# Two-layer trunk of differential attention, gated convolution and feed-forward blocks with normalization

A Trainium2 kernel in Tile, and a series of changes to it. Each change is traced through the code, then its result is given.

The kernel carries 1024 tokens of width 1024 through an attention and a convolution mixer, each followed by a gated feed-forward block. Matrix operands are split into high and low parts and multiplied on the Tensor engine in the three `PASSES`, while the Scalar, Vector and GpSimd engines split, evacuate and combine. Each feed-forward block runs 22 `pair_steps` units. Layer 0 stores its results in `phd` for `down_steps`; layer 1 combines pairs of units in `finish` and stores seven slices per pair in `phs` for `down_pair_steps`. Tiles share a fixed number of slots per tag (five for `s2`, three for `s4`, one for `xn`), tracked accesses supply the waits, and the lists `pending` and `stores` postpone some work to a later unit.

## The inputs

The reference program's inputs, by name, type and shape:

~~~text
x: float32 [1, 1024, 1024]
norm_mix_g: float32 [2, 1024]
norm_ffn_g: float32 [2, 1024]
ab_w_in: float32 [1, 1024, 2560]
ab_w_out: float32 [1, 1024, 1024]
diff_lq1: float32 [1, 64]
diff_lk1: float32 [1, 64]
diff_lq2: float32 [1, 64]
diff_lk2: float32 [1, 64]
diff_subln_g: float32 [1, 128]
sg_ln_g: float32 [1, 512]
sg_ln_b: float32 [1, 512]
sg_w: float32 [1, 4, 128, 128]
sg_b: float32 [1, 4, 128]
conv_w_in: float32 [1, 1024, 2048]
conv_b_in: float32 [1, 2048]
conv_dw_w: float32 [1, 31, 1024]
conv_dw_b: float32 [1, 1024]
conv_ln_g: float32 [1, 1024]
conv_ln_b: float32 [1, 1024]
conv_w_out: float32 [1, 1024, 1024]
conv_b_out: float32 [1, 1024]
ffn_w_up: float32 [2, 1024, 5632]
ffn_dw_w: float32 [2, 3, 5632]
ffn_dw_b: float32 [2, 5632]
ffn_w_down: float32 [2, 2816, 1024]
final_norm_g: float32 [1024]
~~~

## The kernel

This version passes the check below. Parts that the changes do not touch are left out, as marked.

~~~python
from contextlib import ExitStack
import numpy as np
import concourse.bass as bass
import concourse.tile as tile
from concourse import mybir
from concourse._compat import with_exitstack
from concourse.masks import make_identity
F32 = mybir.dt.float32
F32R = mybir.dt.float32r
I32 = mybir.dt.int32
BF16 = mybir.dt.bfloat16
AF = mybir.ActivationFunctionType
ALU = mybir.AluOpType
AX = mybir.AxisListType
PSUM = bass.MemoryType.PSUM
DRAM = bass.MemoryType.DRAM
P = 128
S = 1024
D = 1024
NT = S // P
DT = D // P
CH = 512
NCH = S // CH
TPC = CH // P
EPS = 1e-6
HID = 2816
HT = HID // P
CW = 31
PAD = CW - 1
NEG = -1e30
LAMBDA_INIT = 0.2
ROOT_K = 1.0 / (16 * 1.000313 ** 2)
ROOT_MAGIC = float(0x1FBB4F2E)
COL_ENGINES = ((("act", "dve"),) * 2, (("act", "pool"),) * 2)
DOWN_ENGINES = (("act", "pool"), ("act", "pool"))
POOL_TAPS = 7
WRAW = 4
WHL = 8
ROWS = 4
AHEAD0, AHEAD1 = (4, 5), (9, 3, 4)
HH = HT // 2
AHEAD = 5
SLOT = {1: 0, 7: 1, 2: 2, 4: 3, 5: 4, 6: 5, 3: 6}
DP = HT // 2
DEPTH = 3
S2 = 5
S4 = 3
YB = 12
@with_exitstack
def trunk_kernel(ctx: ExitStack, tc: tile.TileContext, x, norm_mix_g, norm_ffn_g, ab_w_in, ab_w_out,
# ... lines 51 to 53 left out
    nc = tc.nc
    pin = tc.keep_in_program_order
    x_in = x[0]
    out_v = out[0]
    const = ctx.enter_context(tc.tile_pool(name="const", bufs=1))
    big = ctx.enter_context(tc.tile_pool(name="big", bufs=2))
    xpool = ctx.enter_context(tc.tile_pool(name="xpool", bufs=2))
    wraw = ctx.enter_context(tc.tile_pool(name="wraw", bufs=WRAW))
    whl = ctx.enter_context(tc.tile_pool(name="whl", bufs=WHL))
    small = ctx.enter_context(tc.tile_pool(name="small", bufs=3))
    wk = ctx.enter_context(tc.tile_pool(name="wk", bufs=1))
    dram = ctx.enter_context(tc.tile_pool(name="dram", bufs=1, space=DRAM))
    psp = {}
    def open_psum(wide):
# ... lines 68 to 70 left out
        for name, n in (("ps2", wide), ("pa", 2), ("pm", 6 - 2 * wide)):
            psp[name] = psp["ctx"].enter_context(tc.tile_pool(name=f"{name}{wide}", bufs=n, space=PSUM))
    open_psum(1)
    ctx.callback(lambda: psp["ctx"].close())
    def bank():
        return psp["pm"].tile([P, 512], F32, tag="pm", name="bank")
    def sbank():
        return psp["pa"].tile([P, 512], F32, tag="pa", name="sbank")
    def bank2():
        return psp["ps2"].tile([P, 1024], F32, tag="ps2", name="bank2")
    def s2(shape, dt=F32):
        return wk.tile(shape, dt, tag="s2", name="s2", bufs=S2)
    def s4(shape, dt=F32):
        return wk.tile(shape, dt, tag="s4", name="s4", bufs=S4)
    def run(steps):
        for f in steps:
            f()
    def interleave(main, shadow, start=0.0, end=1.0):
        n, k = len(main), 0
        for i, f in enumerate(main):
            f()
            frac = ((i + 1) / n - start) / (end - start)
            while k < len(shadow) and frac > 0 and k < frac * len(shadow):
                shadow[k]()
                k += 1
        run(shadow[k:])
    def spread(steps, n):
        return [g for f in steps for g in [f] + [lambda: None] * (n - 1)]
    ident = const.tile([P, P], F32, name="ident")
    make_identity(nc, ident)
    identr = const.tile([P, P], F32R, name="identr")
    nc.vector.tensor_copy(out=identr, in_=ident)
    def rows_to_cols(dst, loads):
        n = sum(c for _, c in loads)
        st = wk.tile([P, P], F32, tag="rtc", name="rtc", bufs=3)
        r = 0
        for ap, c in loads:
            nc.sync.dma_start(out=st[r:r + c, :], in_=ap)
            r += c
        ps = sbank()
        nc.tensor.transpose(ps[:, :n], st[:n, :], ident[:n, :n])
        nc.vector.tensor_copy(out=dst, in_=ps[:, :n])
    def split_hi_lo(raw, hl_hi, hl_lo, hi_eng="act", lo_eng="pool"):
        if hi_eng == "act":
            nc.scalar.copy(out=hl_hi, in_=raw)
        else:
            nc.vector.tensor_copy(out=hl_hi, in_=raw)
        eng = nc.gpsimd if lo_eng == "pool" else nc.vector
        eng.tensor_sub(out=hl_lo, in0=raw, in1=hl_hi.bitcast(F32))
    def stream(load, engines=(("act", "pool"), ("act", "pool"))):
        raw = wraw.tile([P, 1024], F32, tag="raw", name="raw")
        load(raw)
        halves = []
        for h in range(2):
            hl = whl.tile([P, 2, 512], F32R, tag="whl", name="hl")
            split_hi_lo(raw[:, h * 512:(h + 1) * 512], hl[:, 0, :], hl[:, 1, :], *engines[h])
            halves.append(hl)
        return halves
    PASSES = ((0, 0), (0, 1), (1, 0))
    def load_gain(ap):
        g = wk.tile([P, D], F32, tag="gain", name="gain", bufs=1)
        nc.sync.dma_start(out=g, in_=ap.partition_broadcast(P))
        return g
    def rstd_of(ss, scale, n, tag, out=None):
        v = [small.tile([P, n], F32, tag=f"{tag}v{i}", name="v") for i in range(2)]
        for vi, k in zip(v, (ROOT_K, 0.25)):
            nc.vector.tensor_scalar(out=vi, in0=ss, scalar1=scale * k, scalar2=EPS * k, op0=ALU.mult, op1=ALU.add)
        y = small.tile([P, n], F32, tag=tag + "y", name="y")
        nc.vector.tensor_scalar(out=y.bitcast(I32), in0=v[0].bitcast(I32), scalar1=0.5, scalar2=ROOT_MAGIC,
                                op0=ALU.mult, op1=ALU.add)
        q = small.tile([P, n], F32, tag=tag + "q", name="q")
# ... lines 142 to 153 left out
    def rms_tile(xt, gain, junk, out=None):
        ss = small.tile([P, 1], F32, tag="ss", name="ss")
        nc.scalar.activation(out=junk, in_=xt.rearrange("p (j c) -> p j c", c=P), func=AF.Square, accum_out=ss)
        r = rstd_of(ss, 1.0 / D, 1, "n")
        if out is None:
            out = wk.tile([P, D], F32, tag="xn", name="xn", bufs=1)
        nc.vector.scalar_tensor_tensor(out=out, in0=xt, scalar=r, in1=gain, op0=ALU.mult, op1=ALU.mult)
        return out
    def new_big():
        return big.tile([P, 2, DT, CH], F32R, tag="big", name="big")
    def tok(t):
        return slice((t % TPC) * P, (t % TPC + 1) * P)
# ... lines 166 to 184 left out
    def norm_steps(c, src, gain_ap, dst, in_place=False, hb=None, spill=None):
        def f(t):
            xt = src(t)
            if t % TPC == 0:
                dst["gain"] = load_gain(gain_ap)
                dst[c] = new_big()
            junk = dst[c][:, 0, :, tok(t)]
            if spill is not None:
                nc.sync.dma_start(out=spill[0][t * P:(t + 1) * P, :], in_=xt)
            xn = rms_tile(xt, dst["gain"], junk, xt if in_place else None)
            if spill is not None:
                nc.sync.dma_start(out=spill[1][t * P:(t + 1) * P, :], in_=xn)
            transpose_split(xn, dst[c], t, hb)
        return [lambda t=t: f(t) for t in range(c * TPC, (c + 1) * TPC)]
# ... lines 199 to 202 left out
    def col_steps(load, hT, ts, fin, early=False):
        units = []
        def f(t):
            if t is None or not units:
                units_of()
            if t is None:
                return
            late = [delayed.pop(0)] if len(delayed) >= DEPTH else []
            mm(t, late)
# ... lines 212 to 214 left out
        def mm(t, late):
            ps = bank()
            n = 0
            for d in range(DT):
                for sa, sw in PASSES:
                    nc.tensor.matmul(ps, lhsT=hT[t // TPC][:, sa, d, tok(t)], rhs=units[d][:, sw, :],
                                     start=(n == 0), stop=(n == 3 * DT - 1))
                    n += 1
            run(late)
            after = fin(ps, t)
            if after:
                delayed.append(after)
        steps = [lambda t=t: f(t) for t in ts]
        return [lambda: f(None)] + steps if early else steps
    def plain_cols(w, c0):
        def f(raw, dp):
            nc.sync.dma_start(out=raw.rearrange("p (two c) -> p two c", two=2),
                              in_=w[dp * 256:(dp + 1) * 256, c0:c0 + 512].rearrange("(two p) c -> p two c", p=P))
        return f
    def two_cols(w, c0, c1):
        def f(raw, dp):
            rv = raw.rearrange("p (two c) -> p two c", two=2)
            for i, c in enumerate((c0, c1)):
                nc.sync.dma_start(out=rv[:, :, i * 256:(i + 1) * 256],
                                  in_=w[dp * 256:(dp + 1) * 256, c:c + 256].rearrange("(two p) c -> p two c", p=P))
# ... lines 240 to 254 left out
    def xtile(t):
        return xr[t // TPC][:, t % TPC, :]
    og = dram.tile([S, D], F32, name="og")
    vd = dram.tile([S, 512], F32, name="vd")
    kd = dram.tile([P, 8, S], F32, name="kd")
    qd = dram.tile([P, 8, 2, S], F32, name="qd")
    xd = [dram.tile([S, D], F32, name=f"xd{l}") for l in range(2)]
    phd = dram.tile([P, HT, 2, S], F32, name="phd")
    pcd = dram.tile([P, HT, 2, CH], F32, name="pcd")
    phs = dram.tile([P, 7, HH, CH], F32, name="phs")
    xnd = dram.tile([S, D], F32, name="xnd")
    M = ExitStack()
    mp = M.enter_context(tc.tile_pool(name="mix", bufs=1))
    hT0 = {}
    def x_load(t):
        xt = mp.tile([P, D], F32, tag="e", name="xt", bufs=3)
# ... lines 271 to 285 left out
    def qk_fin(hp):
        def f(ps, t):
            psv = ps.rearrange("p (a m c) -> p a m c", a=2, c=64)
            tab = mp.tile([P, 2, 2, 64], F32, tag="tab", name="tab", bufs=1)
# ... lines 290 to 298 left out
            nc.vector.tensor_add(out=t1, in0=t1, in1=t2)
            rq = s4([P, 4, 3, 64], F32R)
            rk = mp.tile([P, 4, 2, 64], F32R, tag="held", name="held", bufs=DEPTH + 1)
            for r, a in ((rq, 0), (rk, 1)):
                split_hi_lo(t1[:, a], r[:, :, 0, :], r[:, :, 1, :])
            nc.scalar.copy(out=rq[:, :, 2, :], in_=t1[:, 0])
            def second():
                qab = s4([P, 4, 2, P])
                for g in range(2):
                    pq = bank()
# ... lines 309 to 315 left out
                kst = mp.tile([P, 4, P], F32, tag="sec", name="sec", bufs=1)
# ... lines 317 to 324 left out
    def att_steps(c, h):
        st = {}
        nk = (c + 1) * CH
        def load():
            flush()
            qk = xpool.tile([P, 4096], F32R, tag="x16", name="qk")
# ... lines 331 to 335 left out
            for u in range(c + 1):
                vh = mp.tile([P, TPC, P], F32, tag="vh", name="vh", bufs=2)
                nc.sync.dma_start(out=vh, in_=vd[u * CH:(u + 1) * CH, h * P:(h + 1) * P].rearrange("(t p) e -> p t e", p=P))
                st["v"].append(vh)
            st["o"] = mp.tile([P, TPC, P], F32, tag="o4", name="o4", bufs=1)
            st["ss"] = small.tile([P, TPC], F32, tag="ss4", name="ss4")
        def unit(i):
# ... lines 343 to 346 left out
            L = (i + 1) * P
# ... lines 348 to 350 left out
            sm = small.tile([P, 2], F32, tag="sm", name="sm")
            nm = small.tile([P, 2], F32, tag="nm", name="nm")
            sc = None
            for m in range(2):
# ... lines 355 to 369 left out
                if nh == 2 or m == 1:
                    for mm in ((m,) if nh == 2 else (0, 1)):
                        if nh == 2 or mm == 0:
                            et = mp.tile([P, S], F32, tag="e", name="e", bufs=3)
                        e = et if nh == 2 else et[:, mm * 512:(mm + 1) * 512]
                        nc.scalar.activation(out=e[:, :L].rearrange("p (u c) -> p u c", u=nh),
                                             in_=scv if nh == 2 else scv[:, mm:mm + 1, :], func=AF.Exp,
                                             bias=nm[:, mm:mm + 1], accum_out=sm[:, mm:mm + 1])
                        es.append(e)
            rs = small.tile([P, 2], F32, tag="rs", name="rs")
            nc.vector.reciprocal(out=rs, in_=sm)
            cf = small.tile([P, 1], F32, tag="cf", name="cf")
# ... lines 382 to 385 left out
            aT = mp.tile([P, S], F32, tag="aT", name="aT", bufs=1)
# ... lines 387 to 407 left out
    def gate_fin(j):
        st = {}
        def f(ps, t):
            if t == 0:
                lngb = mp.tile([P, 2, 256], F32, tag="lngb", name="lngb", bufs=1)
# ... lines 413 to 416 left out
            mv = small.tile([P, 2, 2], F32, tag="mv4", name="mv4", bufs=2)
            uz = mp.tile([P, 512], F32, tag="held", name="held", bufs=DEPTH + 1)
            nc.scalar.activation(out=uz, in_=ps, func=AF.Gelu_apprx_tanh)
            zn = uz[:, 256:512]
            for g in range(2):
                bs = small.tile([P, 6], F32, tag="bst", name="bst")
# ... lines 423 to 431 left out
            def second():
# ... lines 433 to 436 left out
                gt = mp.tile([P, 256], F32, tag="sec", name="sec", bufs=1)
# ... lines 438 to 444 left out
    def qk_steps(hp):
        return col_steps(two_cols(w_in, hp * 256, 512 + hp * 256), hT0, range(NT), qk_fin(hp))
    def gate_steps(j):
        return col_steps(two_cols(w_in, 1536 + j * 256, 2048 + j * 256), hT0, range(NT), gate_fin(j))
    ogT = {}
    def og_steps(c):
        def f(t):
            if t % TPC == 0:
                ogT[c] = new_big()
            ot = mp.tile([P, D], F32, tag="e", name="ot", bufs=3)
            nc.sync.dma_start(out=ot, in_=og[t * P:(t + 1) * P, :])
            transpose_split(ot, ogT[c], t)
# ... lines 457 to 459 left out
            def f(ps, t):
                if half == 0 and t % TPC == 0:
                    prepare(c)
                xt = xtile(t)[:, half * 512:(half + 1) * 512]
                nc.vector.tensor_add(out=xt, in0=ps, in1=xt)
                if after:
                    after(xt, half)
            return f
        return [f for half in range(2) for f in col_steps(plain_cols(w, half * 512), actT, range(c * TPC, (c + 1) * TPC), fin(half))]
    dws = []
    def sums(jj, a11, a21, a12, a22):
        sx = wk.tile([P, 2, CH], F32, tag="xn", name="sx", bufs=1)
        s1, s2_ = sx[:, 0, :], sx[:, 1, :]
        nc.gpsimd.tensor_add(out=s1, in0=a21, in1=a22)
        nc.gpsimd.tensor_sub(out=a21, in0=a11, in1=a21)
        nc.gpsimd.tensor_sub(out=s2_, in0=s1, in1=a11)
        s4_ = s2([P, CH])
        nc.vector.tensor_sub(out=s4_, in0=a12, in1=s2_)
        stores.append(lambda: pin(nc.sync.dma_start(out=phs[:, 4:6, jj, :], in_=sx)))
        stores.append(lambda: pin(nc.sync.dma_start(out=phs[:, 6, jj, :], in_=s4_)))
    def store_split(y, hi, j, cols):
        nc.scalar.copy(out=hi, in_=y)
        lo = y.bitcast(F32R)
        nc.vector.tensor_sub(out=lo, in0=y, in1=hi.bitcast(F32))
        for i, part in enumerate((hi, lo)):
            stores.append(lambda i=i, part=part: pin(nc.sync.dma_start(out=phd[:, j, i, cols], in_=part.bitcast(F32))))
    pending, stores = [], []
    def settle():
        while pending:
            pending.pop(0)()
    def part(raw, lo_eng):
        hl = whl.tile([P, 2, 512], F32R, tag="whl", name="hl")
        split_hi_lo(raw, hl[:, 0, :], hl[:, 1, :], lo_eng=lo_eng)
        return hl.rearrange("p s (d c) -> p s d c", c=P)
    def product(ps, hv, rhs, start, stop):
        i = 0
        for d in range(4):
            for sw, sa in PASSES:
                nc.tensor.matmul(ps, lhsT=hv[:, sw, d, :], rhs=rhs(sa, d), start=(start and i == 0),
                                 stop=(stop and i == 11), skip_group_check=True)
                i += 1
    def ahead_steps(l, hT, js):
        def f(j):
            g = wraw.tile([P, 1024], F32, tag="raw", name="raw")
            nc.sync.dma_start(out=g.rearrange("p (d c) -> p d c", c=P),
                              in_=ffn_w_up[l][:, (HT + j) * P:(HT + j + 1) * P].rearrange("(d p) c -> p d c", p=P))
            pc = s4([P, 2, CH])
            a1, a2 = part(g[:, :512], "pool"), part(g[:, 512:], "pool")
            A, B = bank(), bank()
            product(A, a1, lambda sa, d: hT[0][:, sa, d, :], True, True)
            nc.scalar.copy(out=pc[:, 0, :], in_=A)
            product(B, a2, lambda sa, d: hT[0][:, sa, 4 + d, :], True, True)
            nc.vector.tensor_add(out=pc[:, 1, :], in0=B, in1=pc[:, 0, :])
            nc.sync.dma_start(out=pcd[:, j, :, :], in_=pc)
        return [lambda j=j: f(j) for j in js]
    def combos(l, hT, up_pool):
        T = {}
        def f(k):
            if k == 0:
                T["row"] = []
                T[1], T[2] = (xpool.tile([P, 2, 4, CH], F32R, tag="x16", name="t12") for _ in range(2))
                T[3] = up_pool.tile([P, 2, 4, CH], F32R, name="t3")
            xs = []
            for c in range(2):
                t = c * TPC + k
                xt = s4([P, D]) if c else up_pool.tile([P, D], F32, tag="row", name="xa", bufs=ROWS)
                nc.sync.dma_start(out=xt, in_=xnd[t * P:(t + 1) * P, :])
                xs.append(xt)
            xa, xb = xs
            nc.vector.tensor_sub(out=xa[:, :512], in0=xb[:, :512], in1=xa[:, :512])
            nc.vector.tensor_sub(out=xb[:, :512], in0=xb[:, 512:], in1=xb[:, :512])
            nc.vector.tensor_sub(out=xb[:, 512:], in0=xb[:, 512:], in1=xa[:, :512])
            nc.vector.tensor_sub(out=xa[:, 512:], in0=xa[:, 512:], in1=xb[:, 512:])
            for i, src in ((1, xa[:, :512]), (3, xb[:, :512]), (2, xb[:, 512:])):
                turn(src, T[i][:, 0, :, tok(k)], T[i][:, 1, :, tok(k)])
            T["row"].append(xa)
        def turn(src, hi, lo):
            ps = sbank()
# ... lines 538 to 542 left out
        def last(k):
            turn(T["row"][k][:, 512:], hT[1][:, 0, 0:4, tok(k)], hT[1][:, 1, 0:4, tok(k)])
        return [lambda k=k: f(k) for k in range(TPC)], [lambda k=k: last(k) for k in range(TPC)], T
    def pair_steps(l, hT, T, js, ahead, up_pool):
        dw, w_up = dws[l], ffn_w_up[l]
        B = {1: lambda sa, d: hT[0][:, sa, d, :], 2: lambda sa, d: hT[0][:, sa, 4 + d, :],
# ... lines 549 to 551 left out
        def row():
            r = up_pool.tile([P, S + 2], F32, tag="row", name="row", bufs=ROWS)
            nc.gpsimd.memset(r[:, :2], 0.0)
            return r
        def conv(r, ct):
            y = bank2()
            nc.scalar.activation(out=y, in_=r[:, 2:], func=AF.Identity, scale=dw[:, 2, ct:ct + 1], bias=dw[:, 3, ct:ct + 1])
            for k in (1, 0):
                nc.vector.scalar_tensor_tensor(out=y, in0=r[:, k:k + S], scalar=dw[:, k, ct:ct + 1], in1=y,
                                               op0=ALU.mult, op1=ALU.add)
            return y
        def f(j):
            g, v = (wraw.tile([P, 1024], F32, tag="raw", name="raw") for _ in range(2))
            for raw, ct in ((g, HT + j), (v, j)):
                nc.sync.dma_start(out=raw.rearrange("p (d c) -> p d c", c=P),
                                  in_=w_up[:, ct * P:(ct + 1) * P].rearrange("(d p) c -> p d c", p=P))
            g1, g2, v1, v2 = g[:, :512], g[:, 512:], v[:, :512], v[:, 512:]
            early = j in ahead
            rg, rv_, p1 = row(), row(), up_pool.tile([P, CH], F32, tag="p1", name="p1", bufs=2)
            if early:
                nc.sync.dma_start(out=p1, in_=pcd[:, j, 0, :])
                nc.sync.dma_start(out=rg[:, 2:2 + CH], in_=pcd[:, j, 1, :])
            run(stores)
            stores.clear()
            s = s2([P, 512])
            if not early:
                a1 = part(g1, "pool")
            nc.vector.tensor_add(out=s, in0=v1, in1=v2)
            a5 = part(s, "dve")
            nc.vector.tensor_sub(out=v1, in0=g1, in1=v1)
            nc.vector.tensor_sub(out=s, in0=s, in1=g1)
            a6 = part(s, "pool")
            nc.gpsimd.tensor_sub(out=s, in0=g2, in1=s)
            a3 = part(s, "pool")
            a7 = part(v1, "pool")
            if not early:
                a2 = part(g2, "pool")
            a4 = part(v2, "pool")
            A, C = bank(), bank()
            p5, u2 = s2([P, CH]), s2([P, CH])
            if not early:
                product(A, a1, B[1], True, False)
                nc.scalar.copy(out=p1, in_=A)
            product(C, a5, B[5], True, False)
            if early:
                nc.vector.tensor_add(out=p5, in0=C, in1=p1)
            else:
                nc.scalar.copy(out=p5, in_=C)
            product(A, a6, B[6], early, False)
            if early:
                nc.vector.tensor_add(out=u2, in0=A, in1=p1)
            else:
                nc.scalar.copy(out=u2, in_=A)
            product(C, a3, B[3], False, True)
            nc.vector.tensor_add(out=rg[:, 2 + CH:], in0=C, in1=u2)
            settle()
            product(A, a7, B[7], False, False)
            nc.vector.tensor_add(out=rv_[:, 2 + CH:], in0=A, in1=p5)
            if not early:
                Bk = bank()
                product(Bk, a2, B[2], True, True)
                nc.vector.tensor_add(out=rg[:, 2:2 + CH], in0=Bk, in1=p1)
            yg = up_pool.tile([P, S], F32, tag="yg", name="yg", bufs=1)
            nc.scalar.activation(out=yg, in_=conv(rg, HT + j), func=AF.Silu)
            product(A, a4, B[4], False, True)
            if early:
                nc.vector.tensor_add(out=rv_[:, 2:2 + CH], in0=A, in1=p1)
            else:
                nc.scalar.copy(out=rv_[:, 2:2 + CH], in_=A)
            yv = s4([P, S])
            nc.vector.tensor_tensor(out=yv, in0=conv(rv_, j), in1=yg, op=ALU.mult)
            if l == 0:
                store_split(yv, s4([P, S], F32R), j, slice(0, S))
            elif j < HH:
                pair["a"] = yv
            else:
                pending.append(lambda: finish(j - HH, pair["a"], yv))
        def finish(jj, ya, yb):
            sums(jj, ya[:, :CH], ya[:, CH:], yb[:, :CH], yb[:, CH:])
            for i, y in ((0, ya), (2, yb)):
                stores.append(lambda i=i, y=y: pin(nc.sync.dma_start(out=phs[:, i:i + 2, jj, :],
                                                                     in_=y.rearrange("p (i c) -> p i c", i=2))))
        pair = {}
        return [lambda j=j: f(j) for j in js]
    def down_pair_steps(l, dpool):
        w_dn = ffn_w_down[l]
        W, banks = {}, {}
        ADDS = {5: [(1, 1)], 3: [(0, 1)], 2: [(0, 0)], 1: [(0, 0)], 6: [(0, 1)], 7: [(1, 1)], 4: [(1, 0)]}
        ORDER, QUARTER = (2, 1, 5, 3, 6, 7, 4), {2: (1, 0), 1: (0, 0), 5: (0, 1), 3: (1, 1)}
        def place(jj):
            if jj < 2:
                W[jj] = [wraw.tile([P, 1024], F32, tag="raw", name="w0") for _ in range(2)]
            elif jj == HH - 1:
                W[jj] = [dpool.tile([P, 1024], F32, name=f"wl{i}") for i in range(2)]
            else:
                if (jj - 2) % 4 == 0:
                    W["big"] = big.tile([P, 8, 1024], F32, tag="big", name="wb")
                i = 2 * ((jj - 2) % 4)
                W[jj] = [W["big"][:, i, :], W["big"][:, i + 1, :]]
        def load(n, jj):
            k, h = QUARTER[n]
            dst, r = W[jj][k][:, h * 512:(h + 1) * 512], (k * HH + jj) * P
            pin(nc.sync.dma_start(out=dst, in_=w_dn[r:r + P, h * 512:(h + 1) * 512]))
        def weight(n, jj):
            if n == 2:
                place(jj)
                load(2, jj)
            (b11, b12), (b21, b22) = [(w[:, :512], w[:, 512:]) for w in W[jj]]
            if n == 5:
                t1 = s2([P, 512])
                nc.vector.tensor_sub(out=t1, in0=b12, in1=b11)
                return t1
            if n == 3:
                pin(nc.vector.tensor_sub(out=b12, in0=b22, in1=b12))
            if n == 6:
                pin(nc.vector.tensor_add(out=b11, in0=b11, in1=b12))
            if n == 7:
                pin(nc.vector.tensor_sub(out=b21, in0=b21, in1=b11))
            return {3: b22, 2: b21, 1: b11, 6: b11, 7: b12, 4: b21}[n]
        def unit(raw, lo_eng):
            hl = whl.tile([P, 2, 512], F32R, tag="whl", name="hl")
            split_hi_lo(raw, hl[:, 0, :], hl[:, 1, :], lo_eng=lo_eng)
            return hl
        def f(n, js):
            if js[0] == 0 and n == 1:
                banks["a"] = [bank() for _ in range(TPC)]
            if js[0] == 0 and n in (2, 5):
                two = bank2()
                banks["c"] = [sbank(), sbank(), two[:, :512], two[:, 512:]]
            ps, end = banks["c" if n in (2, 5, 3) else "a"], js[-1] == HH - 1
            if n == 2 and js[0] < 5:
                if js[0] == 0:
                    banks["early"] = xpool.tile([P, 8, 512], F32, tag="x16", name="early")
                raw = banks["early"][:, js[0]:js[0] + 2, :]
            else:
                raw = dpool.tile([P, 2, 512], F32, tag="ph", name="ph", bufs=4)
            nc.sync.dma_start(out=raw[:, :len(js), :], in_=phs[:, SLOT[n], js[0]:js[-1] + 1, :])
            us = []
            for i, jj in enumerate(js):
                us.append((unit(weight(n, jj), "dve"), unit(raw[:, i, :], "dve")))
                p = ORDER.index(n) * HH + jj + AHEAD
                if p // HH in (1, 2, 3):
                    load(ORDER[p // HH], p % HH)
            for grp in [us] if end else [[u] for u in us]:
                for k in range(TPC):
                    i, m = 0, 3 * len(grp)
                    for w, a in grp:
                        for sa, sw in PASSES:
                            nc.tensor.matmul(ps[k], lhsT=a[:, sa, k * P:(k + 1) * P], rhs=w[:, sw, :],
                                             start=(n in (5, 2, 1) and js[0] == 0 and i == 0),
                                             stop=(end and n in (3, 2, 4) and i == m - 1), skip_group_check=True)
                            i += 1
                    if end:
                        for r, h in ADDS[n]:
                            xt = xtile(r_tile(n, k))[:, h * 512:(h + 1) * 512]
                            nc.vector.tensor_add(out=xt, in0=ps[k], in1=xt)
        def r_tile(n, k):
            return ADDS[n][0][0] * TPC + k
        groups = [[0]] + [[i, i + 1] for i in range(1, HH, 2)]
        return [lambda n=n, js=js: f(n, js) for n in ORDER for js in groups]
    def down_steps(l, c):
        w_dn = ffn_w_down[l]
        st = {}
        def f(half, dp):
            if dp == 0:
                st["ps"] = [bank() for _ in range(TPC)]
            wd = stream(lambda raw: plain_cols(w_dn, half * 512)(raw, dp), DOWN_ENGINES)
            ph = [whl.tile([P, 2, 512], F32R, tag="whl", name="ph") for _ in range(2)]
            for i in range(2):
                nc.sync.dma_start(out=ph[i].bitcast(F32), in_=phd[:, 2 * dp + i, :, c * CH:(c + 1) * CH])
            if dp == DP - 2:
                st["held"] = (wd, ph)
                return
            held = [(wd, ph)]
            if dp == DP - 1:
                held.insert(0, st["held"])
            for k in range(TPC):
                n, ps = 0, st["ps"][k]
                for wds, phs in held:
                    for i in range(2):
                        for sa, sw in PASSES:
                            nc.tensor.matmul(ps, lhsT=phs[i][:, sa, k * P:(k + 1) * P], rhs=wds[i][:, sw, :],
                                             start=(dp == 0 and n == 0), stop=(dp == DP - 1 and n == 11))
                            n += 1
                if dp == DP - 1:
                    xt = xtile(c * TPC + k)[:, half * 512:(half + 1) * 512]
                    nc.vector.tensor_add(out=xt, in0=ps, in1=xt)
        return [lambda half=half, dp=dp: f(half, dp) for half in range(2) for dp in range(DP)]
    def x_from(src):
        def f(c):
            xr[c] = xpool.tile([P, TPC, D], F32, tag="x16", name="xr")
            nc.sync.dma_start(out=xr[c], in_=src[c * CH:(c + 1) * CH, :].rearrange("(t p) d -> p t d", p=P))
        return f
    def order(l):
        return list(range(HT)) if l == 0 else [j for k in range(HH) for j in (k, HH + k)]
    maskb = mp.tile([P, P], BF16, name="maskb")
    identb = mp.tile([P, P], BF16, name="identb")
    nc.vector.tensor_copy(out=identb, in_=ident)
    mf = wk.tile([P, P], F32, tag="rtc", name="rtc", bufs=3)
    nc.gpsimd.memset(mf, 0.0)
    nc.gpsimd.affine_select(out=mf, in_=mf, compare_op=ALU.is_ge, fill=NEG, base=0,
                            pattern=[[-1, P]], channel_multiplier=1)
    nc.vector.tensor_copy(out=maskb, in_=mf)
    lv = s2([P, 4, 64])
    for i, ap in enumerate((diff_lq1, diff_lk1, diff_lq2, diff_lk2)):
        nc.sync.dma_start(out=lv[:, i, :], in_=ap[0].partition_broadcast(P))
    lp = s2([P, 2, 64])
    lvv = lv.rearrange("p (a b) c -> p a b c", b=2)
    nc.vector.tensor_tensor(out=lp, in0=lvv[:, :, 0, :], in1=lvv[:, :, 1, :], op=ALU.mult)
    ls = mp.tile([P, 2], F32, name="ls")
    nc.vector.reduce_sum(out=ls, in_=lp, axis=AX.X)
    nc.scalar.activation(out=ls, in_=ls, func=AF.Exp)
    nlam = mp.tile([P, 1], F32, name="nlam")
    nc.vector.tensor_sub(out=nlam, in0=ls[:, 1:2], in1=ls[:, 0:1])
    nc.vector.tensor_scalar_add(out=nlam, in0=nlam, scalar1=-LAMBDA_INIT)
    g08 = mp.tile([P, P], F32, name="g08")
    nc.sync.dma_start(out=g08, in_=diff_subln_g[0].partition_broadcast(P))
    nc.vector.tensor_scalar_mul(out=g08, in0=g08, scalar1=1.0 - LAMBDA_INIT)
    sgwT = mp.tile([P, 4, P], F32, name="sgwT")
    sgbT = mp.tile([P, 4], F32, name="sgbT")
    rows_to_cols(sgbT, [(sg_b[0], 4)])
    for g in range(4):
        st = wk.tile([P, P], F32, tag="rtc", name="rtc", bufs=3)
        nc.sync.dma_start(out=st, in_=sg_w[0, g])
        nc.gpsimd.affine_select(out=st, in_=st, compare_op=ALU.is_ge, fill=0.0, base=0,
                                pattern=[[-1, P]], channel_multiplier=1)
        ps = sbank()
        nc.tensor.transpose(ps[:, :P], st, ident)
        nc.vector.tensor_copy(out=sgwT[:, g, :], in_=ps[:, :P])
    cw = const.tile([P, DT, CW], F32, name="cw")
    cb = const.tile([P, 40], F32, name="cb")
    yhalo = const.tile([P, DT, PAD], F32, name="yhalo")
    nc.gpsimd.memset(yhalo, 0.0)
    for l in range(2):
        dws.append(const.tile([P, 4, 2 * HT], F32, name=f"dw{l}"))
    def const_steps():
        rv = lambda ap: ap.rearrange("(c p) -> c p", p=P)
        def taps(c):
            st = wk.tile([CW, P], F32, tag="rtc", name="rtc", bufs=3)
            nc.sync.dma_start(out=st, in_=conv_dw_w[0, :, c * P:(c + 1) * P])
            ps = sbank()
            nc.tensor.transpose(ps[:, :CW], st, ident[:CW, :CW])
            nc.vector.tensor_copy(out=cw[:, c, :], in_=ps[:, :CW])
        steps = [lambda l=l, k=k: rows_to_cols(dws[l][:, k, :], [(rv(ffn_dw_w[l, k] if k < 3 else ffn_dw_b[l]), 2 * HT)])
                 for l in range(2) for k in range(4)]
        steps += [lambda c=c: taps(c) for c in range(DT)]
        return steps + [lambda: rows_to_cols(cb, [(rv(conv_b_in[0]), 16), (rv(conv_dw_b[0]), 8), (rv(conv_ln_g[0]), 8),
                                                  (rv(conv_ln_b[0]), 8)])]
    interleave(qk_steps(0), const_steps())
    hF0 = {}
    open_psum(2)
    att = [att_steps(c, h) for h in range(4) for c in range(NCH)]
# ... lines 804 to 811 left out
    def ffn_rest(l, hT, ahead, late):
        with tc.tile_pool(name=f"up{l}", bufs=1) as up_pool:
            first, last, T = combos(l, hT, up_pool)
            interleave(late, first + last, 0.0, 1.0)
            run(pair_steps(l, hT, T, order(l), ahead, up_pool))
    def ahead_of(l, hT, counts):
        js = [2 * k for k in range(counts[0] + counts[1])] if l == 0 else order(1)[::2] + order(1)[1::2]
        js = js[:sum(counts)]
        steps = ahead_steps(l, hT, js)
        parts = [steps[sum(counts[:i]):sum(counts[:i + 1])] for i in range(len(counts))]
        return set(js), parts
    a0, (mid0, late0) = ahead_of(0, hF0, AHEAD0)
    interleave(mid0, norm_steps(1, xtile, norm_ffn_g[0], hF0, hb=bank, spill=(xd[0], xnd)), 0.0, 0.8)
    ffn_rest(0, hF0, a0, late0)
    run(stores)
    stores.clear()
    C = ExitStack()
    cp = C.enter_context(tc.tile_pool(name="conv", bufs=1))
    def conv_in_steps(c, hT, ys, wide=False):
        def f(ct):
            wa = chan_unit(conv_w_in[0], ct)
            wg = chan_unit(conv_w_in[0], DT + ct)
            y = cp.tile([P, PAD + CH], F32, tag="yb", name="yb", bufs=YB)
            nc.scalar.copy(out=y[:, :PAD], in_=yhalo[:, ct, :])
            two = bank2() if wide else None
            pa = chan_mm(wa, hT[c], two[:, :512] if wide else None)
            pg = chan_mm(wg, hT[c], two[:, 512:] if wide else None)
            sg = s2([P, CH])
            nc.scalar.activation(out=sg, in_=pg, func=AF.Sigmoid, bias=cb[:, 8 + ct:9 + ct])
            nc.vector.scalar_tensor_tensor(out=y[:, PAD:], in0=pa, scalar=cb[:, ct:ct + 1], in1=sg,
                                           op0=ALU.add, op1=ALU.mult)
            if c < NCH - 1:
                nc.scalar.copy(out=yhalo[:, ct, :], in_=y[:, CH:])
            ys.append(y)
        return [lambda ct=ct: f(ct) for ct in range(DT)]
    def dw_steps(ys):
        st = {}
        def begin(ct):
# ... lines 850 to 853 left out
            st["ap"] = ap = cp.tile([P, CH], F32, tag="ap", name="ap", bufs=1)
            nc.scalar.activation(out=ap, in_=y[:, 0:CH], func=AF.Copy, scale=cw[:, ct, 0:1])
        def pool_tap(ct, k):
            pr = cp.tile([P, CH], F32, tag="pr", name="pr", bufs=2)
# ... lines 858 to 862 left out
        def end(ct):
            nc.vector.tensor_tensor(out=ys[ct][:, PAD:], in0=st["acc"], in1=st["ap"], op=ALU.add)
        steps = []
        for ct in range(DT):
            steps.append(lambda ct=ct: begin(ct))
            ptaps = list(range(1, 1 + POOL_TAPS))
            dtaps = list(range(1 + POOL_TAPS, PAD))
            while dtaps or ptaps:
                if ptaps:
                    steps.append(lambda ct=ct, k=ptaps.pop(0): pool_tap(ct, k))
                for _ in range(4):
                    if dtaps:
                        steps.append(lambda ct=ct, k=dtaps.pop(0): dve_tap(ct, k))
            steps.append(lambda ct=ct: end(ct))
        return steps
    def ln_steps(c, ys, acT):
        def f(t):
            if t % TPC == 0:
                acT[c] = new_big()
            ps = bank2()
            bs = small.tile([P, 2, 6], F32, tag="cst2", name="cst2")
            for ct in range(DT):
                nc.tensor.transpose(ps[:, ct * P:(ct + 1) * P], ys[ct][:, PAD + (t % TPC) * P:PAD + (t % TPC + 1) * P], ident)
            for half in range(2):
                nc.vector.bn_stats(out=bs[:, half, :], in_=ps[:, half * 512:(half + 1) * 512])
            mv = small.tile([P, 2], F32, tag="mv", name="mv")
            nc.vector.bn_aggr(out=mv, in_=bs)
            r = rstd_of(mv[:, 1:2], 1.0, 1, "c")
            nb = small.tile([P, 1], F32, tag="nb", name="nb")
            nc.vector.scalar_tensor_tensor(out=nb, in0=mv[:, 0:1], scalar=-1.0, in1=r, op0=ALU.mult, op1=ALU.mult)
            yn = cp.tile([P, D], F32, tag="yn", name="yn", bufs=1)
            nc.scalar.activation(out=yn, in_=ps, func=AF.Identity, scale=r, bias=nb)
            for half in range(2):
                pt = sbank()
                sl = cp.tile([P, 512], F32, tag="sl", name="sl", bufs=1)
                for k in range(4):
                    ct = half * 4 + k
                    nc.tensor.transpose(pt[:, k * P:(k + 1) * P], yn[:, ct * P:(ct + 1) * P], ident)
                for k in range(4):
                    ct = half * 4 + k
                    nc.scalar.activation(out=sl[:, k * P:(k + 1) * P], in_=pt[:, k * P:(k + 1) * P], func=AF.Silu,
                                         scale=cb[:, 24 + ct:25 + ct], bias=cb[:, 32 + ct:33 + ct])
                hs = slice(half * 4, half * 4 + 4)
                split_hi_lo(sl.rearrange("p (c k) -> p c k", k=P), acT[c][:, 0, hs, tok(t)], acT[c][:, 1, hs, tok(t)],
                            lo_eng="dve")
        return [lambda t=t: f(t) for t in range(c * TPC, (c + 1) * TPC)]
    def out_bias(c):
        st = {}
        def f(xt, half):
            if half not in st:
                st[half] = s2([P, 512])
                nc.sync.dma_start(out=st[half], in_=conv_b_out[0, half * 512:(half + 1) * 512].partition_broadcast(P))
            nc.gpsimd.tensor_add(out=xt, in0=xt, in1=st[half])
# ... lines 916 to 918 left out
    for c in range(NCH):
        x_from(xd[0])(c)
    run(down_steps(0, 0))
    d1 = down_steps(0, 1)
    interleave(d1[:4], norm_steps(0, xtile, norm_mix_g[1], hC, hb=sbank), 0.0, 1.0)
    d1, ci = d1[4:], conv_in_steps(0, hC, ys[0], True)
    run([ci[0], d1[0], ci[1], d1[1]])
    interleave([f for pair in zip(ci[2:], d1[2:8]) for f in pair] + d1[8:], dw_steps(ys[0]), 0.0, 1.0)
    ci = conv_in_steps(1, hC, ys[1])
    run([f for pair in zip(norm_steps(1, xtile, norm_mix_g[1], hC, hb=sbank), ln_steps(0, ys[0], acT)) for f in pair])
    run(ci[:4])
    dws1 = dw_steps(ys[1])
    interleave(out_steps(conv_w_out[0], acT, 0, lambda c: None, out_bias(0)) + ci[4:], dws1[:len(dws1) // 2], 0.0, 1.0)
    a1, (ahead1, mid1, late1) = ahead_of(1, hF1, AHEAD1)
    interleave(norm_steps(0, xtile, norm_ffn_g[1], hF1, spill=(xd[1], xnd)) +
               ahead1,
               dws1[len(dws1) // 2:] + spread(ln_steps(1, ys[1], acT), 16), 0.0, 0.9)
    run(out_steps(conv_w_out[0], acT, 1, lambda c: None, out_bias(1)))
    interleave(mid1,
               norm_steps(1, xtile, norm_ffn_g[1], hF1, spill=(xd[1], xnd)), 0.0, 0.3)
    C.close()
    ffn_rest(1, hF1, a1, late1)
    def final_steps(c):
        st = {}
        def f(t):
            if t % TPC == 0:
                st["g"] = load_gain(final_norm_g)
            xt = xtile(t)
            junk = wk.tile([P, D], F32, tag="xn", name="xn", bufs=1)
            ss = small.tile([P, 2], F32, tag="sm", name="ss2")
            for h in range(2):
                hs = slice(h * 512, (h + 1) * 512)
                nc.scalar.activation(out=junk[:, hs], in_=xt[:, hs], func=AF.Square, accum_out=ss[:, h:h + 1])
            nc.vector.tensor_add(out=ss[:, 0:1], in0=ss[:, 0:1], in1=ss[:, 1:2])
            halves = [slice(h * 512, (h + 1) * 512) for h in range(2)]
            g = st["g"]
            late = c * TPC + TPC - t
            for h, hs in enumerate(halves):
                if late > 1 or h == 1:
                    eng = nc.vector if late == 1 or (late == 2 and h == 1) else nc.gpsimd
                    eng.tensor_mul(out=xt[:, hs], in0=xt[:, hs], in1=g[:, hs])
            r = rstd_of(ss[:, 0:1], 1.0 / D, 1, "n")
            for h, hs in enumerate(halves):
                if late > 1 or h == 1:
                    nc.scalar.activation(out=xt[:, hs], in_=xt[:, hs], func=AF.Copy, scale=r)
                else:
                    nc.vector.scalar_tensor_tensor(out=xt[:, hs], in0=xt[:, hs], scalar=r, in1=g[:, hs],
                                                   op0=ALU.mult, op1=ALU.mult)
                nc.sync.dma_start(out=out_v[t * P:(t + 1) * P, hs], in_=xt[:, hs])
        return [lambda t=t: f(t) for t in range(c * TPC, (c + 1) * TPC)]
    with tc.tile_pool(name="down", bufs=1) as dpool:
        ds = down_pair_steps(1, dpool)
        k = 5 * len(ds) // 7
        run(ds[:2])
        settle()
        run(stores)
        run(ds[2:4])
        x_from(xd[1])(0)
        run(ds[4:9])
        x_from(xd[1])(1)
        run(ds[9:k])
        interleave(ds[k:], final_steps(0), 0.0, 0.8)
        run(final_steps(1))
_INS = ["x", "norm_mix_g", "norm_ffn_g", "ab_w_in", "ab_w_out", "diff_lq1", "diff_lk1", "diff_lq2", "diff_lk2",
        "diff_subln_g", "sg_ln_g", "sg_ln_b", "sg_w", "sg_b", "conv_w_in", "conv_b_in", "conv_dw_w", "conv_dw_b",
        "conv_ln_g", "conv_ln_b", "conv_w_out", "conv_b_out", "ffn_w_up", "ffn_dw_w", "ffn_dw_b", "ffn_w_down",
        "final_norm_g"]
def rope_tables():
    f = np.float32
# ... lines 988 to 992 left out
def kernel(**inputs):
# ... lines 994 to 997 left out
    for name in _INS:
        a = np.ascontiguousarray(inputs[name])
        arrays[f"in_{name}"] = a
        args.append(nc.dram_tensor(f"in_{name}", a.shape, mybir.dt.from_np(a.dtype), kind="ExternalInput").ap())
    tab = rope_tables()
    arrays["rope_tab"] = tab
    args.append(nc.dram_tensor("rope_tab", tab.shape, F32, kind="ExternalInput").ap())
    args.append(nc.dram_tensor("out_0", (1, S, D), F32, kind="ExternalOutput").ap())
# ... lines 1006 to 1010 left out
~~~

## The check

Each version is built for the chip and then run in the instruction-level simulator with its race detector on. The run must end, and the outputs must be finite and agree with the reference within bounds. A version can fail by a data race (a PSUM bank conflict among them), a semaphore race, a deadlock, NaN or inf, wrong values, a read of memory that it has not written, or a refusal by the build. The simulator fills memory that was never written with NaN and refuses most reads of bytes that still belong to an earlier tile. Tile gives a tile its slot at its first write; tiles of one tag take their slots in the order in which the code first writes them, while other ready work may be reordered; a deadlock over slots is found when the kernel is built.

## Change 1, to the kernel above

~~~diff
--- before.py
+++ after.py
@@ -580,13 +580,14 @@
             a5 = part(s, "dve")
             nc.vector.tensor_sub(out=v1, in0=g1, in1=v1)
             nc.vector.tensor_sub(out=s, in0=s, in1=g1)
-            a6 = part(s, "pool")
+            a6 = part(s, "dve")
             nc.gpsimd.tensor_sub(out=s, in0=g2, in1=s)
             a3 = part(s, "pool")
             a7 = part(v1, "pool")
             if not early:
                 a2 = part(g2, "pool")
             a4 = part(v2, "pool")
+            settle()
             A, C = bank(), bank()
             p5, u2 = s2([P, CH]), s2([P, CH])
             if not early:
@@ -604,7 +605,6 @@
                 nc.scalar.copy(out=u2, in_=A)
             product(C, a3, B[3], False, True)
             nc.vector.tensor_add(out=rg[:, 2 + CH:], in0=C, in1=u2)
-            settle()
             product(A, a7, B[7], False, False)
             nc.vector.tensor_add(out=rv_[:, 2 + CH:], in0=A, in1=p5)
             if not early:
~~~

The low half of `a6` is now computed on the Vector engine, and `settle()` in `pair_steps` moves from after the write of `rg[:, 2 + CH:]` to before `A, C = bank(), bank()`. Two things are to be checked: whether `s4_`, now first written before `p5` and `u2`, leaves the `s2` slots obtainable, and whether `finish` still receives the matching `pair["a"]` and `yv`.

`s2` has `S2 = 5` slots. A layer-1 unit that settles now first writes `s`, `s4_`, `p5` and `u2`; the unit before it wrote `s`, `p5` and `u2`. Counted from that earlier unit, `s4_` is the fifth tile. The sixth, `p5`, takes over the earlier `s`, whose last reader, `a3 = part(s, "pool")`, stands in the earlier unit. The store of `s4_` waits in `stores`, but the next unit calls `run(stores)` before `s = s2([P, 512])`. Each slot is thus released by an instruction that stands earlier in the code than the tile wanting it, and no wait closes a circle.

`order(1)` runs 0, 11, 1, 12 and so on. Unit 11+k appends `lambda: finish(j - HH, pair["a"], yv)`: `j` and `yv` belong to that call, and `pair["a"]` is read when the lambda runs. Unit k+1 settles before its own `pair["a"] = yv`, so unit k's tile is still named. Unit 21's lambda runs after `run(ds[:2])`, with unit 10's tile in place. Every pair matches.

Verdict: it passes the check.

Result: the version passed the check.

## Change 2, on top of change 1

~~~diff
--- before.py
+++ after.py
@@ -587,7 +587,6 @@
             if not early:
                 a2 = part(g2, "pool")
             a4 = part(v2, "pool")
-            settle()
             A, C = bank(), bank()
             p5, u2 = s2([P, CH]), s2([P, CH])
             if not early:
@@ -605,6 +604,7 @@
                 nc.scalar.copy(out=u2, in_=A)
             product(C, a3, B[3], False, True)
             nc.vector.tensor_add(out=rg[:, 2 + CH:], in0=C, in1=u2)
+            settle()
             product(A, a7, B[7], False, False)
             nc.vector.tensor_add(out=rv_[:, 2 + CH:], in0=A, in1=p5)
             if not early:
@@ -627,10 +627,9 @@
             else:
                 pending.append(lambda: finish(j - HH, pair["a"], yv))
         def finish(jj, ya, yb):
+            nc.sync.dma_start(out=phs[:, 2:4, jj, :], in_=yb.rearrange("p (i c) -> p i c", i=2))
             sums(jj, ya[:, :CH], ya[:, CH:], yb[:, :CH], yb[:, CH:])
-            for i, y in ((0, ya), (2, yb)):
-                stores.append(lambda i=i, y=y: pin(nc.sync.dma_start(out=phs[:, i:i + 2, jj, :],
-                                                                     in_=y.rearrange("p (i c) -> p i c", i=2))))
+            nc.sync.dma_start(out=phs[:, 0:2, jj, :], in_=ya.rearrange("p (i c) -> p i c", i=2))
         pair = {}
         return [lambda j=j: f(j) for j in js]
     def down_pair_steps(l, dpool):
~~~

`settle()` returns to after the write of `rg[:, 2 + CH:]`, and `finish` issues the `yb` and `ya` stores at once and unpinned, on either side of `sums`. Two things are to be checked: whether the `ya` store carries the `a21` that `sums` rewrites in place while `yb` needs nothing from it, and whether every `phs` slice is stored before `down_pair_steps` loads it.

`sums` receives the halves of `ya` as `a11` and `a21`, and those of `yb` as `a12` and `a22`. Its only write into them is `nc.gpsimd.tensor_sub(out=a21, in0=a11, in1=a21)`; `a12` and `a22` are only read. The early `yb` store therefore copies final data to slots 2 and 3. The `ya` store follows `sums` and reads the bytes which that subtraction writes, so the tracked dependency holds it back even without `pin`. Slot 0 gets `a11`, and slot 1 the difference that `SLOT` gives to product 7.

`finish` for `jj` 0 to 9 runs in units 1 to 10, and the queued stores of `sx` and `s4_` go out at the start of the unit after. For `jj` 10 it runs after `run(ds[:2])`, with `run(stores)` directly behind it. The groups are [0], [1, 2] up to [9, 10], so `ds[:2]` loads slot 2 for `jj` 0 to 2 only, and `jj` 10 is first loaded by `ds[5]`. Every slice is stored ahead of its load in the code, and the dependency through `phs` makes the load wait.

Verdict: it passes the check.

Result: the version passed the check.

## Change 3, on top of change 1

~~~diff
--- before.py
+++ after.py
@@ -475,8 +475,8 @@
         nc.gpsimd.tensor_sub(out=s2_, in0=s1, in1=a11)
         s4_ = s2([P, CH])
         nc.vector.tensor_sub(out=s4_, in0=a12, in1=s2_)
-        stores.append(lambda: pin(nc.sync.dma_start(out=phs[:, 4:6, jj, :], in_=sx)))
-        stores.append(lambda: pin(nc.sync.dma_start(out=phs[:, 6, jj, :], in_=s4_)))
+        nc.sync.dma_start(out=phs[:, 4:6, jj, :], in_=sx)
+        nc.sync.dma_start(out=phs[:, 6, jj, :], in_=s4_)
     def store_split(y, hi, j, cols):
         nc.scalar.copy(out=hi, in_=y)
         lo = y.bitcast(F32R)
@@ -587,7 +587,6 @@
             if not early:
                 a2 = part(g2, "pool")
             a4 = part(v2, "pool")
-            settle()
             A, C = bank(), bank()
             p5, u2 = s2([P, CH]), s2([P, CH])
             if not early:
@@ -605,6 +604,7 @@
                 nc.scalar.copy(out=u2, in_=A)
             product(C, a3, B[3], False, True)
             nc.vector.tensor_add(out=rg[:, 2 + CH:], in0=C, in1=u2)
+            settle()
             product(A, a7, B[7], False, False)
             nc.vector.tensor_add(out=rv_[:, 2 + CH:], in0=A, in1=p5)
             if not early:
~~~

`sums` now issues the `sx` and `s4_` stores directly and unpinned, while `finish` still defers those of `ya` and `yb`, and `settle()` returns to after the write of `rg[:, 2 + CH:]`. Two things are to be checked: whether `sx` and `s4_` release their `xn` and `s2` slots before the next tiles need them, and whether all `phs` stores precede the loads in `down_pair_steps`.

The tag `xn` has one buffer and `s2` has five. `sx` is written on GpSimd, read by `s4_`'s subtraction, and last read by the store now issued in the same `sums` call. The next `sums` comes at least one whole unit later, so the release of `sx` precedes the next `xn` tile in the code. In `s2` the order is `s`, `p5`, `u2`, `s4_`, then three tiles of the next unit, then `s` and `p5` of the one after. That last `p5` is the fifth tile after `s4_`, whose store stands in the code two units earlier. Both slots come free without waiting on later work.

In layer 1 only the two pinned stores of `ya` and `yb` still queue. `finish` for `jj` 0 to 9 runs in unit `jj`+1, and the unit after calls `run(stores)`; unit 21 issues those of `jj` 9. For `jj` 10, `settle()` and `run(stores)` stand between `run(ds[:2])` and `run(ds[2:4])`. `ds[:2]` loads slot 2 for `jj` 0 to 2, and `jj` 10 first appears in `ds[5]`. All stores therefore precede their loads.

Verdict: it passes the check.

Result: the version passed the check.

## Change 4, on top of change 2

~~~diff
--- before.py
+++ after.py
@@ -102,7 +102,7 @@
     nc.vector.tensor_copy(out=identr, in_=ident)
     def rows_to_cols(dst, loads):
         n = sum(c for _, c in loads)
-        st = wk.tile([P, P], F32, tag="rtc", name="rtc", bufs=3)
+        st = wk.tile([P, P], F32, tag="rtc", name="rtc", bufs=4)
         r = 0
         for ap, c in loads:
             nc.sync.dma_start(out=st[r:r + c, :], in_=ap)
@@ -475,8 +475,8 @@
         nc.gpsimd.tensor_sub(out=s2_, in0=s1, in1=a11)
         s4_ = s2([P, CH])
         nc.vector.tensor_sub(out=s4_, in0=a12, in1=s2_)
-        stores.append(lambda: pin(nc.sync.dma_start(out=phs[:, 4:6, jj, :], in_=sx)))
-        stores.append(lambda: pin(nc.sync.dma_start(out=phs[:, 6, jj, :], in_=s4_)))
+        nc.sync.dma_start(out=phs[:, 4:6, jj, :], in_=sx)
+        nc.sync.dma_start(out=phs[:, 6, jj, :], in_=s4_)
     def store_split(y, hi, j, cols):
         nc.scalar.copy(out=hi, in_=y)
         lo = y.bitcast(F32R)
@@ -587,6 +587,7 @@
             if not early:
                 a2 = part(g2, "pool")
             a4 = part(v2, "pool")
+            settle()
             A, C = bank(), bank()
             p5, u2 = s2([P, CH]), s2([P, CH])
             if not early:
@@ -604,14 +605,13 @@
                 nc.scalar.copy(out=u2, in_=A)
             product(C, a3, B[3], False, True)
             nc.vector.tensor_add(out=rg[:, 2 + CH:], in0=C, in1=u2)
-            settle()
             product(A, a7, B[7], False, False)
             nc.vector.tensor_add(out=rv_[:, 2 + CH:], in0=A, in1=p5)
             if not early:
                 Bk = bank()
                 product(Bk, a2, B[2], True, True)
                 nc.vector.tensor_add(out=rg[:, 2:2 + CH], in0=Bk, in1=p1)
-            yg = up_pool.tile([P, S], F32, tag="yg", name="yg", bufs=1)
+            yg = s4([P, S])
             nc.scalar.activation(out=yg, in_=conv(rg, HT + j), func=AF.Silu)
             product(A, a4, B[4], False, True)
             if early:
@@ -746,7 +746,7 @@
     maskb = mp.tile([P, P], BF16, name="maskb")
     identb = mp.tile([P, P], BF16, name="identb")
     nc.vector.tensor_copy(out=identb, in_=ident)
-    mf = wk.tile([P, P], F32, tag="rtc", name="rtc", bufs=3)
+    mf = wk.tile([P, P], F32, tag="rtc", name="rtc", bufs=4)
     nc.gpsimd.memset(mf, 0.0)
     nc.gpsimd.affine_select(out=mf, in_=mf, compare_op=ALU.is_ge, fill=NEG, base=0,
                             pattern=[[-1, P]], channel_multiplier=1)
@@ -770,7 +770,7 @@
     sgbT = mp.tile([P, 4], F32, name="sgbT")
     rows_to_cols(sgbT, [(sg_b[0], 4)])
     for g in range(4):
-        st = wk.tile([P, P], F32, tag="rtc", name="rtc", bufs=3)
+        st = wk.tile([P, P], F32, tag="rtc", name="rtc", bufs=4)
         nc.sync.dma_start(out=st, in_=sg_w[0, g])
         nc.gpsimd.affine_select(out=st, in_=st, compare_op=ALU.is_ge, fill=0.0, base=0,
                                 pattern=[[-1, P]], channel_multiplier=1)
@@ -786,7 +786,7 @@
     def const_steps():
         rv = lambda ap: ap.rearrange("(c p) -> c p", p=P)
         def taps(c):
-            st = wk.tile([CW, P], F32, tag="rtc", name="rtc", bufs=3)
+            st = wk.tile([CW, P], F32, tag="rtc", name="rtc", bufs=4)
             nc.sync.dma_start(out=st, in_=conv_dw_w[0, :, c * P:(c + 1) * P])
             ps = sbank()
             nc.tensor.transpose(ps[:, :CW], st, ident[:CW, :CW])
@@ -822,8 +822,6 @@
     a0, (mid0, late0) = ahead_of(0, hF0, AHEAD0)
     interleave(mid0, norm_steps(1, xtile, norm_ffn_g[0], hF0, hb=bank, spill=(xd[0], xnd)), 0.0, 0.8)
     ffn_rest(0, hF0, a0, late0)
-    run(stores)
-    stores.clear()
     C = ExitStack()
     cp = C.enter_context(tc.tile_pool(name="conv", bufs=1))
     def conv_in_steps(c, hT, ys, wide=False):
@@ -970,7 +968,6 @@
         k = 5 * len(ds) // 7
         run(ds[:2])
         settle()
-        run(stores)
         run(ds[2:4])
         x_from(xd[1])(0)
         run(ds[4:9])
~~~

The stores in `sums` become immediate, `settle()` moves earlier, `yg` joins the `s4` ring, `rtc` gets four buffers, and both `run(stores)` calls outside `pair_steps` go. Two things are to be checked: whether every `phd` store queued by `store_split` is issued before `down_steps(0, ...)` loads it, and whether three `s4` slots suffice for `yg`, `yv` and the tiles still held.

`store_split` still appends its two stores per unit to `stores`, and the only call left that runs them is `run(stores)` inside a `pair_steps` unit. Unit j+1 thus issues the stores of unit j. `order(0)` ends at 21 and no unit of layer 0 follows, so the stores to `phd[:, 21, 0, :]` and `phd[:, 21, 1, :]` stay queued until the first unit of `ffn_rest(1, hF1, a1, late1)`.

Before that, `run(down_steps(0, 0))` reaches `dp` = 10 and `i` = 1 and loads `phd[:, 2 * dp + i, :, c * CH:(c + 1) * CH]`, which is row 21. Nothing has written any element of it. The store stands later in the code, so tracking makes the store wait for the load, never the reverse. The simulator's fill is NaN.

The `s4` ring itself holds. A layer-0 unit writes `yg`, `yv` and `hi`: the multiply frees `yg`, and the next unit's stores free the other two. In layer 1, `settle()` stores `ya` and `yb` ahead of the next `yg`. The down phase therefore reads unwritten data.

Verdict: it produces NaN or inf.

Result: the version produced NaN or inf.

~~~text
NonfiniteError: phd_100 has 131072 nan elements, 100%
~~~

## Change 5, on top of change 2

~~~diff
--- before.py
+++ after.py
@@ -102,7 +102,7 @@
     nc.vector.tensor_copy(out=identr, in_=ident)
     def rows_to_cols(dst, loads):
         n = sum(c for _, c in loads)
-        st = wk.tile([P, P], F32, tag="rtc", name="rtc", bufs=3)
+        st = wk.tile([P, P], F32, tag="rtc", name="rtc", bufs=4)
         r = 0
         for ap, c in loads:
             nc.sync.dma_start(out=st[r:r + c, :], in_=ap)
@@ -475,15 +475,15 @@
         nc.gpsimd.tensor_sub(out=s2_, in0=s1, in1=a11)
         s4_ = s2([P, CH])
         nc.vector.tensor_sub(out=s4_, in0=a12, in1=s2_)
-        stores.append(lambda: pin(nc.sync.dma_start(out=phs[:, 4:6, jj, :], in_=sx)))
-        stores.append(lambda: pin(nc.sync.dma_start(out=phs[:, 6, jj, :], in_=s4_)))
+        nc.sync.dma_start(out=phs[:, 4:6, jj, :], in_=sx)
+        nc.sync.dma_start(out=phs[:, 6, jj, :], in_=s4_)
     def store_split(y, hi, j, cols):
         nc.scalar.copy(out=hi, in_=y)
         lo = y.bitcast(F32R)
         nc.vector.tensor_sub(out=lo, in0=y, in1=hi.bitcast(F32))
         for i, part in enumerate((hi, lo)):
-            stores.append(lambda i=i, part=part: pin(nc.sync.dma_start(out=phd[:, j, i, cols], in_=part.bitcast(F32))))
-    pending, stores = [], []
+            nc.sync.dma_start(out=phd[:, j, i, cols], in_=part.bitcast(F32))
+    pending = []
     def settle():
         while pending:
             pending.pop(0)()
@@ -571,8 +571,6 @@
             if early:
                 nc.sync.dma_start(out=p1, in_=pcd[:, j, 0, :])
                 nc.sync.dma_start(out=rg[:, 2:2 + CH], in_=pcd[:, j, 1, :])
-            run(stores)
-            stores.clear()
             s = s2([P, 512])
             if not early:
                 a1 = part(g1, "pool")
@@ -587,6 +585,7 @@
             if not early:
                 a2 = part(g2, "pool")
             a4 = part(v2, "pool")
+            settle()
             A, C = bank(), bank()
             p5, u2 = s2([P, CH]), s2([P, CH])
             if not early:
@@ -604,14 +603,13 @@
                 nc.scalar.copy(out=u2, in_=A)
             product(C, a3, B[3], False, True)
             nc.vector.tensor_add(out=rg[:, 2 + CH:], in0=C, in1=u2)
-            settle()
             product(A, a7, B[7], False, False)
             nc.vector.tensor_add(out=rv_[:, 2 + CH:], in0=A, in1=p5)
             if not early:
                 Bk = bank()
                 product(Bk, a2, B[2], True, True)
                 nc.vector.tensor_add(out=rg[:, 2:2 + CH], in0=Bk, in1=p1)
-            yg = up_pool.tile([P, S], F32, tag="yg", name="yg", bufs=1)
+            yg = s4([P, S])
             nc.scalar.activation(out=yg, in_=conv(rg, HT + j), func=AF.Silu)
             product(A, a4, B[4], False, True)
             if early:
@@ -746,7 +744,7 @@
     maskb = mp.tile([P, P], BF16, name="maskb")
     identb = mp.tile([P, P], BF16, name="identb")
     nc.vector.tensor_copy(out=identb, in_=ident)
-    mf = wk.tile([P, P], F32, tag="rtc", name="rtc", bufs=3)
+    mf = wk.tile([P, P], F32, tag="rtc", name="rtc", bufs=4)
     nc.gpsimd.memset(mf, 0.0)
     nc.gpsimd.affine_select(out=mf, in_=mf, compare_op=ALU.is_ge, fill=NEG, base=0,
                             pattern=[[-1, P]], channel_multiplier=1)
@@ -770,7 +768,7 @@
     sgbT = mp.tile([P, 4], F32, name="sgbT")
     rows_to_cols(sgbT, [(sg_b[0], 4)])
     for g in range(4):
-        st = wk.tile([P, P], F32, tag="rtc", name="rtc", bufs=3)
+        st = wk.tile([P, P], F32, tag="rtc", name="rtc", bufs=4)
         nc.sync.dma_start(out=st, in_=sg_w[0, g])
         nc.gpsimd.affine_select(out=st, in_=st, compare_op=ALU.is_ge, fill=0.0, base=0,
                                 pattern=[[-1, P]], channel_multiplier=1)
@@ -786,7 +784,7 @@
     def const_steps():
         rv = lambda ap: ap.rearrange("(c p) -> c p", p=P)
         def taps(c):
-            st = wk.tile([CW, P], F32, tag="rtc", name="rtc", bufs=3)
+            st = wk.tile([CW, P], F32, tag="rtc", name="rtc", bufs=4)
             nc.sync.dma_start(out=st, in_=conv_dw_w[0, :, c * P:(c + 1) * P])
             ps = sbank()
             nc.tensor.transpose(ps[:, :CW], st, ident[:CW, :CW])
@@ -822,8 +820,6 @@
     a0, (mid0, late0) = ahead_of(0, hF0, AHEAD0)
     interleave(mid0, norm_steps(1, xtile, norm_ffn_g[0], hF0, hb=bank, spill=(xd[0], xnd)), 0.0, 0.8)
     ffn_rest(0, hF0, a0, late0)
-    run(stores)
-    stores.clear()
     C = ExitStack()
     cp = C.enter_context(tc.tile_pool(name="conv", bufs=1))
     def conv_in_steps(c, hT, ys, wide=False):
@@ -970,7 +966,6 @@
         k = 5 * len(ds) // 7
         run(ds[:2])
         settle()
-        run(stores)
         run(ds[2:4])
         x_from(xd[1])(0)
         run(ds[4:9])
~~~

The `stores` list is removed so that all its stores issue at once, `settle()` moves ahead of the `A` and `C` banks, `yg` joins the `s4` ring, and `rtc` gets four buffers. Two things are to be checked: whether `ya` and `yb` free their `s4` slots in time for `yg` and `yv`, and whether each `phd` and `phs` slice is stored before its load.

In layer 1 the `s4` tiles come in the order `yg`, `ya` (unit k), `yg`, `yb` (unit 11+k), then `yg` and `yv` of unit k+1. Each `yg` is last read by the multiply that writes the tile after it. So `yb` reuses unit k's `yg`, and unit k+1's `yg` reuses unit 11+k's. The next `yv` needs the slot of `ya` or `yb`; `settle()` stands earlier in unit k+1, and its `finish` issues both stores and all reads in `sums` there. A layer-0 unit uses `yg`, `yv` and `hi`, and `store_split` issues both stores in that unit. Every release precedes its claimant in the code, and three slots suffice.

All 22 layer-0 units issue their two `phd` stores inside `ffn_rest(0, hF0, a0, late0)`, before `run(down_steps(0, 0))`. For `phs`, `finish` of `jj` 0 to 9 runs in units 1 to 10 and writes slots 0 to 6. `jj` 10 is settled after `run(ds[:2])`, which loads only `jj` 0 to 2; `ds[5]` is the first to load `jj` 10. No load precedes its store.

Verdict: it passes the check.

Result: the version passed the check.
